# A change to a kernel

A Trainium2 kernel in Tile. Each change is traced through the code before it is run; then its result is given, and at the end why.

## The inputs

From the reference program:

~~~python
D_MODEL = 1024
BATCH = 1
SEQ = 256
DEPTH = 2
N_MIXERS = 2
PLE_DIM = 256
FFN_HIDDEN = ((8 * D_MODEL // 3 + 255) // 256) * 256
DA_HEADS = 8
DA_HEAD_DIM = D_MODEL // (2 * DA_HEADS)
Q_BLOCK = 128
NA_HEADS = 16
NA_HEAD_DIM = D_MODEL // NA_HEADS
GRID_W = 64
NA_KR = 8
NA_KC = 16
NORM_EPS = 1e-6
SUBLN_EPS = 1e-5
DEPTH_2 = 1
N_META = 16
D_MIX = D_MODEL
HEAD_DIM = 64
D_ATTN = D_MIX // 2
N_ATTN_HEADS = D_ATTN // HEAD_DIM
D_CONV = D_MIX - D_ATTN
N_CONV_GROUPS = D_CONV // HEAD_DIM
CONV_WIDTH = 3
D_FF = 4 * D_MODEL
EPS = 1e-5
NEG_INF = -1e30
D_IN_PROJ = 3 * D_ATTN + N_ATTN_HEADS + 3 * D_CONV
_drawn_inputs = setup_inputs
def setup_inputs(seed=0):
    out = dict(first_inputs(seed))
    for name, value in second_inputs(seed + 1).items():
        if name != "x":
            out[name + "_2"] = value
    return out
def setup_inputs(seed=0):
    import zlib
    import numpy as np
    out = dict(_drawn_inputs(seed))
    spreads = {}
    factors = {'norm_ple': 4.416,
     'da_lambda_k1': 8.0,
     'da_lambda_q2': 8.0,
     'out_norm_g_2': 3.834,
     'norm_mlp_g_2': 3.586,
     'final_norm_g_2': 2.697}
    for name, (base, spread) in spreads.items():
        noise = np.random.default_rng([zlib.crc32(name.encode()), seed]).standard_normal(out[name].shape)
        drawn = base * np.exp(spread * noise) if base else spread * noise
        out[name] = __import__('jax').numpy.asarray(drawn.astype(out[name].dtype))
    for name, factor in factors.items():
        out[name] = (out[name] * factor).astype(out[name].dtype)
    return out
~~~

## The kernel

This version passes the check below. Parts that the changes do not touch are left out, as marked.

~~~python
from contextlib import ExitStack
import concourse.bass as bass
import concourse.tile as tile
from concourse import mybir
from concourse._compat import with_exitstack
F32 = mybir.dt.float32
F32R = mybir.dt.float32r
AF = mybir.ActivationFunctionType
ALU = mybir.AluOpType
AX = mybir.AxisListType
PSUM = bass.MemoryType.PSUM
D = 1024
T = 256
NK = 8
FH = 2816
NFB = FH // 128
NMETA = 16
L2 = T + NMETA
NHALF = 313
RAWB = 8
HB = 5
LA = HB - 2
# ... lines 23 to 34 left out
C_ID, C_DIST, C_MASK, C_IND, NCST = 0, 128, 640, 1184, 1186
class WeightStream:
    def __init__(self, nc, W, rawp, hp):
        self.nc, self.W, self.rawp, self.hp = nc, W, rawp, hp
        self.plan = []
# ... lines 40 to 46 stand in the diff
            t = self.rawp.tile([128, 1024], F32, tag="raw", name=f"raw{j}")
            for c in range(0, 1024, 256 if j == 0 else 1024):
                e = c + (256 if j == 0 else 1024)
                self.nc.sync.dma_start(out=t[:, c:e], in_=self.W[j][:, c:e])
            self.raw[j] = t
            self.ndma += 1
# ... lines 53 to 59 stand in the diff
            for c in range(0, 1024, 256 if j == 0 else 1024):
                e = c + (256 if j == 0 else 1024)
                nc.vector.tensor_tensor(out=lo[:, c:e], in0=raw[:, c:e],
                                        in1=hi[:, c:e].bitcast(F32), op=ALU.subtract)
# ... lines 64 to 66 left out
    def hi_to(self, n):
        for j in range(self.nhi, min(n, NHALF)):
            self.load_to(j + 1)
            hi = self.hp.tile([128, 1024], F32R, tag="whi", name=f"whi{j}", bufs=HB + 1)
            for c in range(0, 1024, 256 if j == 0 else 1024):
                e = c + (256 if j == 0 else 1024)
                self.nc.scalar.copy(out=hi[:, c:e], in_=self.raw[j][:, c:e])
            self.parts[j] = hi
            self.nhi += 1
    def defer(self, fn, keep=3):
# ... lines 77 to 82 stand in the diff
    def take(self, src, n=1):
        i = len(self.plan)
        j, s = divmod(i, 8)
        assert s + n <= 8
        for q in range(n):
            name, layer, r, c = src
            self.plan.append((name, layer, r, c + 128 * q))
        if s == 0:
            self.conv_to(j + 1 + self.la)
            self.flush()
            for _ in range(min(self.pace, len(self.slow))):
                self.slow.pop(0)()
        for old in [q for q in self.parts if q < j]:
            del self.parts[old]
        hi, lo = self.parts[j]
        return hi[:, 128 * s:128 * (s + n)], lo[:, 128 * s:128 * (s + n)]
@with_exitstack
def tile_two_block_transformer(
    ctx: ExitStack,
    tc: tile.TileContext,
    W: bass.AP,
    xT: bass.AP,
    pT: bass.AP,
    metaT: bass.AP,
    vecs: bass.AP,
# ... lines 108 to 114 stand in the diff
    rawp = ctx.enter_context(tc.tile_pool(name="rawp", bufs=RAWB))
    hp = ctx.enter_context(tc.tile_pool(name="hp", bufs=HB))
    cp = ctx.enter_context(tc.tile_pool(name="cp", bufs=1))
    xp = ctx.enter_context(tc.tile_pool(name="xp", bufs=2))
    tp = ctx.enter_context(tc.tile_pool(name="tp", bufs=3))
    psp = ctx.enter_context(tc.tile_pool(name="psp", bufs=8, space=PSUM))
    ws = WeightStream(nc, W, rawp, hp)
    def mm_bank(name="mm"):
        return psp.tile([128, 512], F32, tag="ps", name=name)
    def aux_bank(name="aux"):
        return psp.tile([128, 512], F32, tag="ps", name=name)
    def tmp(tag, n=T, dt=F32, bufs=None):
        return tp.tile([128, n], dt, tag=tag, name=tag, **({"bufs": bufs} if bufs else {}))
# ... lines 128 to 142 left out
    meta = cp.tile([128, NK, NMETA], F32, name="meta")
    nc.sync.dma_start(out=meta, in_=metaT)
    ws.load_to(RAWB)
    ident = cs[:, C_ID:C_ID + 128]
    ones = cp.tile([128, 128], F32, name="ones")
    dve.memset(ones, 1.0)
    onesn = cp.tile([128, 2], F32, name="onesn")
# ... lines 150 to 152 left out
    def V(name, k=0):
        o, n = VEC[name]
        return vec[:, o + k:o + k + 1]
    def mm3(ps, w, x, start, stop):
        wh, wl = w
        xh, xl = x
# ... lines 159 to 165 stand in the diff
            banks = {m: mm_bank(f"mm{m}") for m in g}
            for k in range(nk):
# ... lines 168 to 174 stand in the diff
                    yield step
    def run(steps, hooks=None):
        for i, s in enumerate(steps):
            s()
            if hooks and i in hooks:
                hooks[i]()
    class Norm:
        def __init__(self, g, eps, last=False):
# ... lines 183 to 186 left out
        def block(self, k):
            if not self.last:
                self.x[k] = split_scaled(h[k], V(self.g, k), f"x{k}", later=True)
            self.sumsq(k)
        def sumsq(self, k):
            if k == 0:
                act.activation(out=self.acc, in_=h[k], func=AF.Square)
            else:
                sq = tmp("sq", bufs=2)
# ... lines 196 to 198 left out
        def col(self):
            ws.flush()
            self.r = col_rstd(self.acc, self.eps)
            self.dg = diag(self.r)
        def bcast(self):
            ps = bcast_mm(self.dg)
            self.rb = cp.tile([128, T], F32, tag="rb", name="rb", bufs=2)
            act.copy(out=self.rb, in_=ps[:, :T])
            return ps
        def rhs(self, k):
            return self.x[k]
    def split_scaled(src, gcol, tag, n=T, later=False):
        xh = xp.tile([128, L2], F32R, tag=f"h{tag}", name=f"h{tag}")
        xl = xp.tile([128, L2], F32R, tag=f"l{tag}", name=f"l{tag}")
        split_into(xh[:, :n], xl[:, :n], src, gcol, later)
        return xh[:, :n], xl[:, :n]
    def split_into(xh, xl, src, gcol, later=False):
# ... lines 216 to 224 left out
        ps = aux_bank("colps")
        for tb in range(2):
# ... lines 227 to 229 left out
    def rpow(m, n=2, tag="rc"):
        r = cp.tile([128, 8], F32, tag=tag, name=tag, bufs=4)
        pool.tensor_tensor(out=r[:, :n], in0=m[:, :n], in1=mhalf[:, :n], op=ALU.pow)
        return r
    def col_rstd(acc, eps):
        ms = col_ms(acc)
        m = cp.tile([128, 8], F32, tag="mc", name="mc", bufs=4)
        dve.tensor_scalar(out=m[:, :2], in0=ms, scalar1=eps, scalar2=None, op0=ALU.add)
        return rpow(m)
    def diag(r):
        dg = tmp("dg", bufs=2)
        for tb in range(2):
# ... lines 242 to 244 left out
    def bcast_mm(dg):
        ps = aux_bank("bps")
        for tb in range(2):
            s = slice(128 * tb, 128 * tb + 128)
            pe.matmul(out=ps[:, s], lhsT=ones, rhs=dg[:, s], start=True, stop=True)
        return ps
    def transpose(out, in_):
# ... lines 252 to 267 stand in the diff
            st = {}
            order = [(w, b) for b in range(NFB) for w in ("ffn_w_gate", "ffn_w_up")]
            def evict(m, ps):
                w, b = order[m]
                if w == "ffn_w_gate":
                    g1 = tmp("t1")
# ... lines 274 to 277 left out
                else:
                    hd = tmp("t3")
                    dve.tensor_tensor(out=hd, in0=ps[:, :T], in1=st.pop(b), op=ALU.mult)
                    hh = fp.tile([128, T], F32R, name=f"hh{b}")
                    hl = fp.tile([128, T], F32R, name=f"hl{b}")
                    act.copy(out=hh, in_=hd)
                    ws.defer(lambda: dve.tensor_tensor(
# ... lines 285 to 296 stand in the diff
        def evict(m, ps):
            g1 = tmp("t1")
            dve.tensor_tensor(out=g1, in0=ps[:, :T], in1=nm.rb, op=ALU.mult)
            s = tmp("t2")
            act.activation(out=s, in_=g1, func=AF.Sigmoid)
            t = tmp("t3")
            dve.tensor_tensor(out=t, in0=s, in1=proj[m], op=ALU.mult)
            dve.tensor_tensor(out=h[m], in0=h[m], in1=t, op=ALU.add)
            nxt.block(m)
# ... lines 306 to 321 stand in the diff
            nxt.block(m)
        if not late:
            return gemm_steps(NK, range(NK), lambda c: (name, layer, 128 * c),
                              lambda k: parts[k], evict)
        def steps():
            banks = {}
# ... lines 328 to 340 left out
    def take_n(it, n):
        for _ in range(n):
            s = next(it, None)
            if s is None:
                return
            s()
    def v_natural(name, nm, evict, ahead=None):
        banks = [[mm_bank(f"v{tb}{n}") for n in range(2)] for tb in range(2)]
        for k in range(NK):
            if ahead:
                ahead(k)
            xh, xl = nm.rhs(k)
            for n in range(2):
                wh, wl = ws.take((name, 0, 128 * k, 2 * D + 512 * n), 4)
                for tb in range(2):
                    s = slice(128 * tb, 128 * tb + 128)
                    ps = banks[tb][n]
                    pe.matmul(out=ps, lhsT=xh[:, s], rhs=wh, start=(k == 0), stop=False)
                    pe.matmul(out=ps, lhsT=xh[:, s], rhs=wl, start=False, stop=False)
                    pe.matmul(out=ps, lhsT=xl[:, s], rhs=wh, start=False, stop=(k == NK - 1))
            if k == (NK - 1 if ahead else 2):
# ... lines 362 to 369 stand in the diff
    def diff_attention(nm, nxt):
        with ExitStack() as es:
# ... lines 372 to 380 left out
            def evict_v(tb, n, ps):
                act.activation(out=vt[tb][:, 512 * n:512 * n + 512], in_=ps, func=AF.Copy,
                               scale=nm.r[:, tb:tb + 1])
            def ahead(k):
                if k == 0:
                    nm.block(0)
# ... lines 387 to 393 stand in the diff
            dve.tensor_tensor(out=lp, in0=vec[:, o0:o0 + 2], in1=vec[:, o0 + 2:o0 + 4], op=ALU.mult)
            lps = aux_bank("lps")
            pe.matmul(out=lps[:, :2], lhsT=ones, rhs=lp, start=True, stop=True)
            le = ap.tile([128, 2], F32, name="le", bufs=1)
            act.activation(out=le, in_=lps[:, :2], func=AF.Exp)
            lam = ap.tile([128, 1], F32, name="lam", bufs=1)
# ... lines 400 to 406 stand in the diff
                kt = ap.tile([128, T], F32, tag="k", name="k")
                def evict(m, ps):
# ... lines 409 to 415 stand in the diff
                bt = ap.tile([128, 2, T], F32, tag="bt", name="bt", bufs=2)
                act.mul(out=bt, in_=dist, mul=2.0 ** -(i + 1))
# ... lines 418 to 420 left out
                ps = [aux_bank(f"sc{m}") for m in range(2)]
# ... lines 422 to 462 left out
            def av(i):
                s = S[i]
                ps = aux_bank("av")
                for qb in range(2):
                    for kb in range(2):
                        pe.matmul(out=ps[:, 128 * qb:128 * qb + 128],
# ... lines 469 to 474 stand in the diff
                    sl = slice(128 * qb, 128 * qb + 128)
                    act.activation(out=sq[:, sl], in_=ps[:, sl], func=AF.Square,
                                   accum_out=ss[:, qb:qb + 1])
                m = ap.tile([128, 2], F32, tag="ms", name="ms")
                dve.tensor_scalar(out=m, in0=ss, scalar1=1.0 / 128, scalar2=1e-5, op0=ALU.mult,
# ... lines 480 to 493 stand in the diff
                    transpose(ps[:, sl], s["on"][:, sl])
                o[i] = split_scaled(ps[:, :T], sub8, f"x{i}")
            wo = out_proj("da_w_o", 0, o, nxt, late=True)
            H = 8
            for i in range(H):
                project(i)
# ... lines 500 to 502 left out
                    scores(i - 1)
                if i >= 2:
# ... lines 505 to 510 stand in the diff
            trans(H - 2)
# ... lines 512 to 525 stand in the diff
        with ExitStack() as es:
            ap = es.enter_context(tc.tile_pool(name="na", bufs=3))
            vt = [ap.tile([128, D], F32, name=f"v{tb}", bufs=1) for tb in range(2)]
            bv = ap.tile([128, D], F32, name="bv", bufs=1)
# ... lines 530 to 541 left out
            def evict_v(tb, n, ps):
                sl = slice(512 * n, 512 * n + 512)
# ... lines 544 to 546 left out
            S = {}
            def project(j):
                qt = ap.tile([128, T], F32, tag="q", name="q")
                kt = ap.tile([128, T], F32, tag="k", name="k")
                def evict(m, ps):
# ... lines 552 to 615 left out
            def av(j):
                s = S.pop(j)
                ps = aux_bank("av")
                for hh in range(2):
                    for kb in range(2):
                        c0 = 128 * j + 64 * hh
                        pe.matmul(out=ps[64 * hh:64 * hh + 64, :T], lhsT=vt[kb][:, c0:c0 + 64],
                                  rhs=s["aT"][hh][:, kb], start=(kb == 0), stop=(kb == 1))
# ... lines 624 to 631 stand in the diff
            for i in range(H):
                project(i)
# ... lines 634 to 646 left out
            take_n(wo, 12)
            trans(H - 1)
            take_n(wo, 4)
            av(H - 1)
            run(wo)
    class Norm2(Norm):
# ... lines 653 to 685 stand in the diff
            self.sumsq(k)
            sq = self.acc2 if k == 0 else tmp("sq2", bufs=2)
            act.activation(out=sq, in_=h[k], func=AF.Square, scale=V("nfin", k))
            if k:
                ws.defer(lambda: dve.tensor_tensor(
                    out=self.acc2, in0=self.acc2, in1=sq, op=ALU.add))
        def col(self):
            ws.flush()
            self.r = col_rstd(self.acc, self.eps)
            ms2 = col_ms(self.acc2)
            m = cp.tile([128, 8], F32, tag="mc", name="mc2", bufs=4)
            dve.tensor_tensor(out=m[:, :2], in0=ms2, in1=self.r[:, :2], op=ALU.mult)
            dve.tensor_tensor(out=m[:, :2], in0=m[:, :2], in1=self.r[:, :2], op=ALU.mult)
            dve.tensor_scalar(out=m[:, :2], in0=m[:, :2], scalar1=1e-5, scalar2=None, op0=ALU.add)
            r2 = rpow(m)
            dve.tensor_tensor(out=r2[:, :2], in0=r2[:, :2], in1=self.r[:, :2], op=ALU.mult)
            self.dg = diag(r2)
            self.dg1 = diag(self.r)
        def bcast(self):
            ps = bcast_mm(self.dg)
            act.copy(out=self.R[:, NMETA:], in_=ps[:, :T])
            ps = bcast_mm(self.dg1)
            self.rb = cp.tile([128, T], F32, tag="rb", name="rb1", bufs=2)
            act.copy(out=self.rb, in_=ps[:, :T])
    def mixer2(nm, nxt):
        with ExitStack() as es:
# ... lines 712 to 715 left out
            R8 = ap.tile([128, T], F32, name="R8", bufs=1)
            R2 = ap.tile([128, L2], F32, name="R2", bufs=1)
            cum = ap.tile([32, L2], F32, name="cum", bufs=1)
            cumq = ap.tile([128, 2, 8], F32, name="cumq", bufs=1)
            S = {j: {} for j in range(4)}
            o = {}
            QK = {"k": 512, "q": 0, "v": 1024, "f": 1536, "b": 1544, "c": 2056, "u": 2568}
            def after_bcast():
                nm.bcast()
                act.mul(out=R8, in_=nm.R[:, NMETA:], mul=-0.125)
                act.activation(out=R2, in_=nm.R, func=AF.Square)
            def gate(ps):
                def t(nm_):
# ... lines 729 to 754 stand in the diff
                    c0 = NMETA + 128 * qb
                    pe.transpose(out=ps[:, 32 * qb:32 * qb + 32], in_=cum[:, c0:c0 + 128],
                                 identity=ident[:32, :32])
                dve.tensor_copy(out=cumq, in_=ps[:, :64].rearrange("p (a b) -> p a b", a=2)[:, :, :8])
            def evict_qkv(what, j, ps):
                s = S[j]
                if what == "f":
                    gate(ps)
                elif what == "k":
                    s["k"] = ap.tile([128, L2], F32, tag="k", name="k")
# ... lines 765 to 771 stand in the diff
            def rhs_all(k):
                xh, xl = nm.x[k]
                return xh, xl
# ... lines 775 to 784 stand in the diff
                for i, (a, b) in enumerate(((16, 144), (144, 272), (0, 16))):
                    pe.transpose(out=ps[:b - a, 128 * i:128 * i + 128], in_=s["vT"][:, a:b],
                                 identity=ident)
                v = ap.tile([128, 3, 128], F32, tag="v", name="v")
                act.copy(out=v[:, :2], in_=ps[:, :256].rearrange("p (a b) -> p a b", a=2))
                act.copy(out=v[:16, 2], in_=ps[:16, 256:384])
                s["v"] = v
            def scores(j):
# ... lines 793 to 796 left out
                for hh in range(2):
# ... lines 798 to 803 left out
                    for qb in range(2):
                        nk = NMETA + 128 * (qb + 1)
# ... lines 806 to 809 left out
                    for qb in range(2):
                        nk = NMETA + 128 * (qb + 1)
# ... lines 812 to 842 left out
            def av(j):
# ... lines 844 to 861 left out
                on = ap.tile([128, 4, 64], F32, tag="on", name="on")
                dve.tensor_tensor(out=on, in0=ps[:, :T].rearrange("p (a b) -> p a b", a=4),
                                  in1=rs.to_broadcast([128, 4, 64]), op=ALU.mult)
                sq = tmp("sq", bufs=2)
                act.activation(out=sq, in_=on.rearrange("p a b -> p (a b)"), func=AF.Square)
                ss = ap.tile([128, 4], F32, tag="ss", name="ss")
                dve.tensor_reduce(out=ss, in_=sq.rearrange("p (a b) -> p a b", a=4), axis=AX.X,
                                  op=ALU.add)
                dve.tensor_scalar(out=ss, in0=ss, scalar1=1.0 / 64, scalar2=1e-5, op0=ALU.mult,
# ... lines 871 to 880 stand in the diff
                    transpose(ps[:, sl], on[:, sl])
                o[j] = split_scaled(ps[:, :T], V("ong", j), f"x{j}")
            C = {}
            def evict_conv(what, j, ps):
                if what == "c":
                    C["cu"] = ap.tile([128, L2], F32, tag="cu", name="cu")
                    dve.tensor_tensor(out=C["cu"], in0=ps[:, :L2], in1=R2, op=ALU.mult)
                elif what == "u":
# ... lines 889 to 891 left out
                    act.activation(out=y, in_=cu[:, 14:14 + T], func=AF.Copy, scale=V("cw", j))
                    for kk in (1, 2):
                        dve.scalar_tensor_tensor(out=y, in0=cu[:, 14 + kk:14 + kk + T],
                                                 scalar=V("cw", 4 * kk + j), in1=y, op0=ALU.mult,
                                                 op1=ALU.add)
                    C["y"] = y
# ... lines 898 to 904 stand in the diff
                    C[j] = (y, sq)
# ... lines 906 to 912 stand in the diff
                for tb in range(2):
                    pe.matmul(out=ps[:, 2 * tb:2 * tb + 2], lhsT=sq[:, 128 * tb:128 * tb + 128],
                              rhs=ind, start=True, stop=True)
                m = ap.tile([128, 4], F32, tag="cm", name="cm")
                dve.tensor_scalar(out=m, in0=ps[:, :4], scalar1=1e-5, scalar2=None, op0=ALU.add)
                r = ap.tile([128, 4, 1], F32, tag="cr", name="cr")
                pool.tensor_tensor(out=r[:, :, 0], in0=m, in1=mhalf[:, :4], op=ALU.pow)
                re = ap.tile([128, 4, 64], F32, tag="cre", name="cre")
                dve.tensor_copy(out=re, in_=r.to_broadcast([128, 4, 64]))
                C["re", j] = re
            def conv_out(j):
                y, _ = C.pop(j)
                re = C.pop(("re", j)).rearrange("p a b -> p (a b)")
                ps = aux_bank("cT")
                for tb in range(2):
                    sl = slice(128 * tb, 128 * tb + 128)
# ... lines 929 to 968 stand in the diff
            hid = {}
            def bc():
                ps = nm.bcast()
                act.activation(out=r2b, in_=ps[:, :T], func=AF.Square)
            for half in range(2):
                def evict(m, ps):
                    rl = tmp("t2")
                    act.activation(out=rl, in_=ps[:, :T], func=AF.Relu)
                    sq = tmp("t1")
                    dve.tensor_tensor(out=sq, in0=rl, in1=rl, op=ALU.mult)
                    hh = fp.tile([128, T], F32R, tag=f"hh{m}", name=f"hh{m}")
                    hl = fp.tile([128, T], F32R, tag=f"hl{m}", name=f"hl{m}")
                    act.copy(out=hh, in_=sq)
                    ws.defer(lambda: dve.tensor_tensor(
# ... lines 983 to 998 stand in the diff
                for m in g:
                    def step(k=k, m=m, banks=banks):
                        mm3(banks[m][:, :T], ws.take(("w_ff2_2", 0, 2048 * half + 128 * k, 128 * m)),
                            hid[k], k == 0, k == nk - 1)
# ... lines 1003 to 1008 stand in the diff
    diff_attention(n, nf)
    npl = Norm("nple0", 1e-6)
    ffn(0, nf, npl)
    n = Norm("nmix1", 1e-6)
    ple(0, npl, n)
# ... lines 1014 to 1034 stand in the diff
    c = np.zeros((128, NCST), np.float32)
    c[:, C_ID:C_ID + 128] = np.eye(128, dtype=np.float32)
    p = np.arange(128)[:, None]
    kk = np.arange(T)[None, :]
    for qb in range(2):
        c[:, C_DIST + T * qb:C_DIST + T * qb + T] = np.abs(128 * qb + p - kk)
# ... lines 1041 to 1046 left out
def _layout(inp, np):
    f = {k: np.asarray(v) for k, v in inp.items()}
    def cols(a):
# ... lines 1050 to 1082 left out
    meta = f["meta_tokens_2"].T.reshape(NK, 128, NMETA).transpose(1, 0, 2)
# ... lines 1084 to 1088 left out
    for i, (name, layer, r, c) in enumerate(plan):
# ... lines 1090 to 1098 left out
def kernel(**inputs):
    import numpy as np
    import concourse.bacc as bacc
    from concourse.bass_utils import run_bass_kernel_spmd
    lay = {k: np.ascontiguousarray(v) for k, v in _layout(inputs, np).items()}
# ... lines 1104 to 1114 stand in the diff
~~~

## The check

Each version is built for the chip and then run in the instruction-level simulator with its race detector on. The run must end, and the outputs must be finite and agree with the reference within bounds. A version can fail by a data race, a semaphore race, a deadlock, NaN or inf, wrong values, a read of memory that it has not written, or a refusal by the build. The simulator fills memory that was never written with NaN and refuses most reads of bytes that still belong to an earlier tile. Tile gives a tile its slot at its first write; tiles of one tag take their slots in the order in which the code first writes them, while other ready work may be reordered; a deadlock over slots is found when the kernel is built.

## Change 1, to the kernel above

~~~diff
--- before.py
+++ after.py
@@ -40,7 +40,7 @@
         self.raw, self.parts = {}, {}
         self.ndma = self.nconv = self.nhi = 0
         self.later, self.slow = [], []
-        self.la, self.pace = 0, 3
+        self.la, self.pace = 1, 3
     def load_to(self, n):
         while self.ndma < min(n, NHALF):
             j = self.ndma
@@ -53,7 +53,7 @@
     def conv_to(self, n):
         nc = self.nc
         for j in range(self.nconv, min(n, NHALF)):
-            self.hi_to(j + (2 if self.la else 1))
+            self.hi_to(j + (2 if self.la > 1 else 1))
             raw = self.raw.pop(j)
             hi = self.parts[j]
             lo = self.hp.tile([128, 1024], F32R, tag="wlo", name=f"wlo{j}")
@@ -77,6 +77,9 @@
         while len(self.later) > keep:
             self.later.pop(0)()
         self.later.append(fn)
+    def run_slow(self):
+        while self.slow:
+            self.slow.pop(0)()
     def flush(self):
         while self.later:
             self.later.pop(0)()
@@ -108,7 +111,7 @@
     bvb: bass.AP,
     nab: bass.AP,
     cst: bass.AP,
-    outT: bass.AP,
+    out: bass.AP,
 ):
     nc = tc.nc
     pe, act, dve, pool = nc.tensor, nc.scalar, nc.vector, nc.gpsimd
@@ -159,7 +162,7 @@
         pe.matmul(out=ps, lhsT=wh, rhs=xh, start=start, stop=False)
         pe.matmul(out=ps, lhsT=wl, rhs=xh, start=False, stop=False)
         pe.matmul(out=ps, lhsT=wh, rhs=xl, start=False, stop=stop)
-    def gemm_steps(nk, cols, src, rhs, evict, first=4, n=T):
+    def gemm_steps(nk, cols, src, rhs, evict, first=2, n=lambda m: T):
         nm = len(cols)
         groups = [list(range(min(first, nm)))] + [[m] for m in range(first, nm)]
         for g in groups:
@@ -168,7 +171,10 @@
                 for m in g:
                     def step(k=k, m=m, banks=banks):
                         name, layer, c = src(cols[m])
-                        mm3(banks[m][:, :n], ws.take((name, layer, 128 * k, c)), rhs(k),
+                        x = rhs(k)
+                        if n(m) == T:
+                            x = tuple(a[:, -T:] for a in x)
+                        mm3(banks[m][:, :n(m)], ws.take((name, layer, 128 * k, c)), x,
                             k == 0, k == nk - 1)
                         if k == nk - 1:
                             evict(m, banks[m])
@@ -252,16 +258,20 @@
         k = in_.shape[0]
         pe.transpose(out=out, in_=in_, identity=ident[:k, :k])
     proj = [cp.tile([128, T], F32, name=f"proj{k}") for k in range(NK)]
-    def ple_proj(i):
+    pparts = {}
+    def ple_prep(i):
         ph = tp.tile([128, 2, T], F32R, tag="ph", name="ph", bufs=1)
         pl = tp.tile([128, 2, T], F32R, tag="pl", name="pl", bufs=1)
         act.copy(out=ph, in_=pin[:, i])
         dve.tensor_tensor(out=pl, in0=pin[:, i], in1=ph.bitcast(F32), op=ALU.subtract)
+        pparts[i] = ph, pl
+    def ple_proj(i):
+        ph, pl = pparts[i]
         def evict(m, ps):
             act.copy(out=proj[m], in_=ps[:, :T])
         return gemm_steps(2, range(8), lambda c: ("ple_w_proj", i, 128 * c),
                           lambda k: (ph[:, k], pl[:, k]), evict, first=1)
-    def ffn(i, nm, nxt):
+    def ffn(i, nm, nxt, mid=()):
         with ExitStack() as es:
             fp = es.enter_context(tc.tile_pool(name=f"ffn{i}", bufs=1))
             hid = {}
@@ -285,12 +295,14 @@
                         out=hl, in0=hd, in1=hh.bitcast(F32), op=ALU.subtract))
                     hid[b] = (hh, hl)
             run(gemm_steps(NK, order, lambda c: (c[0], i, 128 * c[1]), nm.rhs, evict),
-                {9: nm.col, 19: nm.bcast})
+                {9: nm.col, 13: nm.bcast})
             def evict2(m, ps):
                 t = tmp("t1")
                 dve.tensor_tensor(out=t, in0=ps[:, :T], in1=nm.rb, op=ALU.mult)
                 dve.tensor_tensor(out=h[m], in0=h[m], in1=t, op=ALU.add)
                 nxt.block(m)
+                if m < len(mid):
+                    mid[m]()
             run(gemm_steps(NFB, range(NK), lambda c: ("ffn_w_down", i, 128 * c),
                            lambda k: hid[k], evict2))
     def ple(i, nm, nxt):
@@ -306,16 +318,16 @@
         gate = gemm_steps(NK, range(NK), lambda c: ("ple_w_gate", i, 128 * c), nm.rhs, evict)
         pj = ple_proj(i) if i else iter(())
         take_n(pj, 4)
-        take_n(gate, 10)
+        take_n(gate, 9)
         nm.col()
         take_n(pj, 2)
-        take_n(gate, 10)
+        take_n(gate, 4)
         nm.bcast()
-        take_n(pj, 2)
-        take_n(gate, 12)
-        for _ in range(4):
+        take_n(gate, 3)
+        for _ in range(5):
             take_n(pj, 2)
             take_n(gate, 8)
+        run(gate)
     def out_proj(name, layer, parts, nxt, late=False):
         def evict(m, ps):
             dve.tensor_tensor(out=h[m], in0=ps[:, :T], in1=h[m], op=ALU.add)
@@ -362,8 +374,6 @@
                 nm.col()
             if k == 4 and not ahead:
                 nm.bcast()
-        if ahead:
-            nm.bcast()
         for tb in range(2):
             for n in range(2):
                 evict(tb, n, banks[tb][n])
@@ -387,7 +397,7 @@
                 ws.flush()
                 if k + 1 < NK:
                     nm.block(k + 1)
-                ws.la = min(LA, k)
+                ws.la = min(LA, max(1, k))
             v_natural("da_w_qkv", nm, evict_v, ahead)
             o0 = VEC["lam"][0]
             lp = ap.tile([128, 2], F32, name="lp", bufs=1)
@@ -400,7 +410,9 @@
             dve.tensor_scalar(out=lam, in0=le[:, 0:1], scalar1=le[:, 1:2], scalar2=lam_init,
                               op0=ALU.subtract, op1=ALU.add)
             rb8 = ap.tile([128, T], F32, name="rb8", bufs=1)
-            act.mul(out=rb8, in_=nm.rb, mul=-0.125)
+            def bc():
+                nm.bcast()
+                act.mul(out=rb8, in_=nm.rb, mul=-0.125)
             S = {}
             def project(i):
                 qt = ap.tile([128, T], F32, tag="q", name="q")
@@ -409,7 +421,7 @@
                     dve.tensor_tensor(out=(qt, kt)[m], in0=ps[:, :T], in1=(rb8, nm.rb)[m],
                                       op=ALU.mult)
                 run(gemm_steps(NK, range(2), lambda c: ("da_w_qkv", 0, D * c + 128 * i), nm.rhs,
-                               evict, first=1))
+                               evict, first=1), None if i else {4: bc})
                 S[i] = dict(q=qt, k=kt)
             def scores(i):
                 s = S[i]
@@ -469,6 +481,10 @@
                                   lhsT=s["aT"][:, kb, 128 * qb:128 * qb + 128],
                                   rhs=vt[kb][:, 128 * i:128 * i + 128],
                                   start=(kb == 0), stop=(kb == 1))
+                s["av"] = ps
+            def av_norm(i):
+                s = S[i]
+                ps = s["av"]
                 ss = ap.tile([128, 2], F32, tag="ss", name="ss")
                 sq = tmp("sq", bufs=2)
                 for qb in range(2):
@@ -480,14 +496,17 @@
                                   op1=ALU.add)
                 r = rpow(m)
                 on = ap.tile([128, T], F32, tag="on", name="on", bufs=2)
-                for qb in range(2):
-                    sl = slice(128 * qb, 128 * qb + 128)
-                    dve.tensor_scalar(out=on[:, sl], in0=ps[:, sl], scalar1=r[:, qb:qb + 1],
-                                      scalar2=None, op0=ALU.mult)
+                def scale():
+                    for qb in range(2):
+                        sl = slice(128 * qb, 128 * qb + 128)
+                        dve.tensor_scalar(out=on[:, sl], in0=ps[:, sl], scalar1=r[:, qb:qb + 1],
+                                          scalar2=None, op0=ALU.mult)
+                ws.defer(scale)
                 s["on"] = on
             o = {}
             def outT_(i):
                 s = S.pop(i)
+                ws.flush()
                 ps = aux_bank("oT")
                 for qb in range(2):
                     sl = slice(128 * qb, 128 * qb + 128)
@@ -505,6 +524,8 @@
                     av(i - 2)
                 if i >= 1:
                     combine(i - 1)
+                if i >= 2:
+                    av_norm(i - 2)
                 if i >= 3:
                     outT_(i - 3)
             take_n(wo, 16)
@@ -512,14 +533,15 @@
             scores(H - 1)
             av(H - 2)
             combine(H - 1)
+            av_norm(H - 2)
             outT_(H - 3)
-            take_n(wo, 4)
+            take_n(wo, 6)
             outT_(H - 2)
-            take_n(wo, 4)
             trans(H - 1)
-            take_n(wo, 4)
+            take_n(wo, 2)
             av(H - 1)
-            take_n(wo, 7)
+            av_norm(H - 1)
+            take_n(wo, 11)
             outT_(H - 1)
             run(wo)
     def nbr_attention(nm, nxt):
@@ -624,8 +646,8 @@
                 xh = xp.tile([128, L2], F32R, tag=f"hx{j}", name=f"hx{j}")
                 xl = xp.tile([128, L2], F32R, tag=f"lx{j}", name=f"lx{j}")
                 act.copy(out=xh[:, :T], in_=ps[:, :T])
-                dve.tensor_tensor(out=xl[:, :T], in0=ps[:, :T], in1=xh[:, :T].bitcast(F32),
-                                  op=ALU.subtract)
+                ws.defer(lambda: dve.tensor_tensor(
+                    out=xl[:, :T], in0=ps[:, :T], in1=xh[:, :T].bitcast(F32), op=ALU.subtract))
                 o[j] = (xh[:, :T], xl[:, :T])
             wo = out_proj("na_w_o", 0, o, nxt, late=True)
             H = 8
@@ -653,33 +675,37 @@
         def __init__(self):
             super().__init__("nfin", 1e-6)
             self.acc2 = tmp("acc2", bufs=1)
+        def prep0(self):
             self.gg = cp.tile([128, NK], F32, name="gg")
             o1, o2 = VEC["nfin"][0], VEC["nmix2"][0]
             dve.tensor_tensor(out=self.gg, in0=vec[:, o1:o1 + NK], in1=vec[:, o2:o2 + NK],
                               op=ALU.mult)
+            self.accm = tmp("accm", 128, bufs=1)
+            dve.memset(self.accm, 0.0)
+            mq = tmp("mq", 128, bufs=1)
+            act.activation(out=mq, in_=meta.rearrange("p k t -> p (k t)"), func=AF.Square)
+            dve.tensor_reduce(out=self.accm[:, :NMETA],
+                              in_=mq.rearrange("p (k t) -> p t k", k=NK), axis=AX.X, op=ALU.add)
+        def prep1(self):
+            ps = aux_bank("colm")
+            pe.matmul(out=ps[:, :2], lhsT=self.accm, rhs=onesn, start=True, stop=True)
+            m = cp.tile([128, 8], F32, tag="mc", name="mcm", bufs=4)
+            dve.tensor_scalar(out=m[:, :1], in0=ps[:, 0:1], scalar1=1e-5, scalar2=None, op0=ALU.add)
+            r = rpow(m, 1)
+            self.dgm = tmp("dgm", 128, bufs=1)
+            ws.defer(lambda: dve.tensor_scalar(out=self.dgm, in0=ident, scalar1=r[:, 0:1],
+                                               scalar2=None, op0=ALU.mult))
+        def prep2(self):
+            ps = aux_bank("bm")
+            pe.matmul(out=ps[:, :128], lhsT=ones, rhs=self.dgm, start=True, stop=True)
+            self.R = cp.tile([128, L2], F32, name="R")
+            act.copy(out=self.R[:, :NMETA], in_=ps[:, :NMETA])
+        def prep3(self):
             for k in range(NK):
                 xh = xp.tile([128, L2], F32R, tag=f"hx{k}", name=f"hx{k}")
                 xl = xp.tile([128, L2], F32R, tag=f"lx{k}", name=f"lx{k}")
                 split_into(xh[:, :NMETA], xl[:, :NMETA], meta[:, k], V("nmix2", k))
                 self.x[k] = (xh, xl)
-            accm = tmp("accm", 128, bufs=1)
-            dve.memset(accm, 0.0)
-            mq = tmp("mq", 128, bufs=1)
-            act.activation(out=mq, in_=meta.rearrange("p k t -> p (k t)"), func=AF.Square)
-            dve.tensor_reduce(out=accm[:, :NMETA], in_=mq.rearrange("p (k t) -> p t k", k=NK),
-                              axis=AX.X, op=ALU.add)
-            ps = aux_bank("colm")
-            pe.matmul(out=ps[:, :2], lhsT=accm, rhs=onesn, start=True, stop=True)
-            m = cp.tile([128, 8], F32, tag="mc", name="mcm", bufs=4)
-            dve.tensor_scalar(out=m[:, :1], in0=ps[:, 0:1], scalar1=1e-5, scalar2=None, op0=ALU.add)
-            r = rpow(m, 1)
-            dg = tmp("dg", bufs=2)
-            dve.tensor_scalar(out=dg[:, :128], in0=ident, scalar1=r[:, 0:1], scalar2=None,
-                              op0=ALU.mult)
-            ps = aux_bank("bm")
-            pe.matmul(out=ps[:, :128], lhsT=ones, rhs=dg[:, :128], start=True, stop=True)
-            self.R = cp.tile([128, L2], F32, name="R")
-            act.copy(out=self.R[:, :NMETA], in_=ps[:, :NMETA])
         def block(self, k):
             xh, xl = self.x[k]
             split_into(xh[:, NMETA:], xl[:, NMETA:], h[k], self.gg[:, k:k + 1], later=True)
@@ -729,26 +755,28 @@
                     return ap.tile([32, L2], F32, tag=nm_, name=nm_, bufs=1)
                 z, e, w, w2, acc = t("fz"), t("fe"), t("fw"), t("fw2"), t("facc")
                 dve.tensor_tensor(out=z, in0=ps[:32, :L2], in1=nm.R[:32], op=ALU.mult)
-                dve.tensor_scalar(out=z, in0=z, scalar1=V("bf")[:32], scalar2=None, op0=ALU.add)
-                dve.tensor_scalar(out=e, in0=z, scalar1=-1.0, scalar2=None, op0=ALU.mult)
-                dve.tensor_tensor(out=e, in0=e, in1=z, op=ALU.min)
-                act.activation(out=e, in_=e, func=AF.Exp)
-                dve.tensor_scalar(out=w, in0=e, scalar1=2.0, scalar2=None, op0=ALU.add)
-                dve.reciprocal(out=w, in_=w)
-                dve.tensor_tensor(out=w, in0=w, in1=e, op=ALU.mult)
-                dve.tensor_tensor(out=w2, in0=w, in1=w, op=ALU.mult)
-                dve.tensor_scalar(out=acc, in0=w2, scalar1=1.0 / 15, scalar2=1.0 / 13,
-                                  op0=ALU.mult, op1=ALU.add)
-                for c in (11, 9, 7, 5, 3, 1):
-                    dve.tensor_tensor(out=acc, in0=acc, in1=w2, op=ALU.mult)
-                    dve.tensor_scalar(out=acc, in0=acc, scalar1=1.0 / c, scalar2=None, op0=ALU.add)
-                dve.scalar_tensor_tensor(out=acc, in0=acc, scalar=2.0, in1=w, op0=ALU.mult,
-                                         op1=ALU.mult)
-                dve.scalar_tensor_tensor(out=acc, in0=z, scalar=0.0, in1=acc, op0=ALU.min,
-                                         op1=ALU.subtract)
-                dve.memset(w, 1.0)
-                dve.tensor_tensor_scan(out=cum, data0=w, data1=acc, initial=0.0, op0=ALU.mult,
-                                       op1=ALU.add)
+                def stt(out, in0, scalar, in1, op0, op1):
+                    ws.slow.append(lambda: dve.scalar_tensor_tensor(
+                        out=out, in0=in0, scalar=scalar, in1=in1, op0=op0, op1=op1))
+                def ts(out, in0, scalar, op):
+                    ws.slow.append(lambda: dve.tensor_scalar(
+                        out=out, in0=in0, scalar1=scalar, scalar2=None, op0=op))
+                ts(z, z, V("bf")[:32], ALU.add)
+                stt(e, z, -1.0, z, ALU.mult, ALU.min)
+                ws.slow.append(lambda: act.activation(out=e, in_=e, func=AF.Exp))
+                ts(w, e, 2.0, ALU.add)
+                ws.slow.append(lambda: dve.reciprocal(out=w, in_=w))
+                stt(w, w, 1.0, e, ALU.mult, ALU.mult)
+                stt(w2, w, 1.0, w, ALU.mult, ALU.mult)
+                ts(acc, w2, 1.0 / 15, ALU.mult)
+                for c in (13, 11, 9, 7, 5, 3):
+                    stt(acc, acc, 1.0 / c, w2, ALU.add, ALU.mult)
+                stt(acc, acc, 1.0, w, ALU.add, ALU.mult)
+                ts(acc, acc, 2.0, ALU.mult)
+                stt(acc, z, 0.0, acc, ALU.min, ALU.subtract)
+                ws.slow.append(lambda: dve.memset(w, 1.0))
+                ws.slow.append(lambda: dve.tensor_tensor_scan(
+                    out=cum, data0=w, data1=acc, initial=0.0, op0=ALU.mult, op1=ALU.add))
             def cum_cols():
                 ps = aux_bank("cq")
                 for qb in range(2):
@@ -765,7 +793,7 @@
                     dve.tensor_tensor(out=s["k"], in0=ps[:, :L2], in1=nm.R, op=ALU.mult)
                 elif what == "q":
                     s["q"] = ap.tile([128, T], F32, tag="q", name="q")
-                    dve.tensor_tensor(out=s["q"], in0=ps[:, NMETA:L2], in1=R8, op=ALU.mult)
+                    dve.tensor_tensor(out=s["q"], in0=ps[:, :T], in1=R8, op=ALU.mult)
                 else:
                     s["vT"] = ap.tile([128, L2], F32, tag="vT", name="vT")
                     dve.tensor_tensor(out=s["vT"], in0=ps[:, :L2], in1=nm.R, op=ALU.mult)
@@ -775,10 +803,12 @@
             def src(c):
                 what, j = c
                 return ("w_in_2", 0, (QK[what] + 128 * j) if what != "f" else -1)
+            def width(items):
+                return lambda m: T if items[m][0] in ("q", "b") else L2
             def project(items, first, hooks=None):
                 run(gemm_steps(NK, items, src, rhs_all,
                                lambda m, ps: evict_qkv(items[m][0], items[m][1], ps),
-                               first=first, n=L2), hooks)
+                               first=first, n=width(items)), hooks)
             def v_trans(j):
                 s = S[j]
                 ps = aux_bank("vt")
@@ -871,10 +901,12 @@
                                   op1=ALU.add)
                 r = ap.tile([128, 4, 1], F32, tag="rr", name="rr")
                 pool.tensor_tensor(out=r[:, :, 0], in0=ss, in1=mhalf[:, :4], op=ALU.pow)
-                dve.tensor_tensor(out=on, in0=on, in1=r.to_broadcast([128, 4, 64]), op=ALU.mult)
+                ws.defer(lambda: dve.tensor_tensor(out=on, in0=on, in1=r.to_broadcast([128, 4, 64]),
+                                                   op=ALU.mult))
                 s["on"] = on
             def out_trans(j):
                 on = S[j]["on"].rearrange("p a b -> p (a b)")
+                ws.flush()
                 ps = aux_bank("oT")
                 for qb in range(2):
                     sl = slice(128 * qb, 128 * qb + 128)
@@ -898,7 +930,7 @@
                 else:
                     y = C["y"]
                     bR = tmp("t1")
-                    dve.tensor_tensor(out=bR, in0=ps[:, NMETA:L2], in1=nm.R[:, NMETA:], op=ALU.mult)
+                    dve.tensor_tensor(out=bR, in0=ps[:, :T], in1=nm.R[:, NMETA:], op=ALU.mult)
                     dve.tensor_tensor(out=y, in0=y, in1=bR, op=ALU.mult)
                     sq = tmp("sq", bufs=2)
                     act.activation(out=sq, in_=y, func=AF.Square)
@@ -906,7 +938,7 @@
             def conv(j, mid=None):
                 items = [("c", j), ("u", j), ("b", j)]
                 run(gemm_steps(NK, items, src, rhs_all,
-                               lambda m, ps: evict_conv(items[m][0], j, ps), first=1, n=L2), mid)
+                               lambda m, ps: evict_conv(items[m][0], j, ps), first=1, n=width(items)), mid)
             def conv_norm(j):
                 y, sq = C[j]
                 ps = aux_bank("cg")
@@ -929,40 +961,46 @@
                     transpose(ps[:, sl], re[:, sl])
                 dve.tensor_tensor(out=y, in0=y, in1=ps[:, :T], op=ALU.mult)
                 o[4 + j] = split_scaled(y, V("ong", 4 + j), f"x{4 + j}")
-            project([("f", 0), ("k", 0), ("q", 0), ("v", 0)], 4, {9: nm.col, 21: after_bcast})
+            def kqv(j):
+                return [("k", j), ("q", j), ("v", j)]
+            project([("f", 0)] + kqv(0), 2, {9: nm.col, 14: after_bcast})
             for k in range(NK):
-                dve.scalar_tensor_tensor(out=h[k], in0=h[k], scalar=V("nfin", k), in1=nm.rb,
-                                         op0=ALU.mult, op1=ALU.mult)
-            project([("k", 1), ("q", 1), ("v", 1)], 1, {7: lambda: v_trans(0)})
+                ws.slow.append(lambda k=k: dve.scalar_tensor_tensor(
+                    out=h[k], in0=h[k], scalar=V("nfin", k), in1=nm.rb, op0=ALU.mult,
+                    op1=ALU.mult))
+            conv(0, {7: lambda: v_trans(0)})
+            project(kqv(1), 1)
+            ws.run_slow()
             cum_cols()
             scores(0)
-            project([("k", 2), ("q", 2), ("v", 2)], 1, {7: lambda: v_trans(1)})
+            project(kqv(2), 1, {3: lambda: conv_norm(0), 7: lambda: v_trans(1),
+                                15: lambda: conv_out(0)})
             trans(0)
             scores(1)
             av(0)
-            project([("k", 3), ("q", 3), ("v", 3)], 1, {7: lambda: v_trans(2)})
+            project(kqv(3), 1, {7: lambda: v_trans(2)})
             out_trans(0)
             trans(1)
             scores(2)
             av(1)
-            conv(0, {7: lambda: v_trans(3)})
+            conv(1, {7: lambda: v_trans(3)})
             out_trans(1)
             trans(2)
             scores(3)
             av(2)
-            conv(1, {7: lambda: conv_norm(0), 15: lambda: conv_out(0)})
+            conv(2, {7: lambda: conv_norm(1), 15: lambda: conv_out(1)})
             out_trans(2)
             trans(3)
-            conv(2, {1: lambda: av(3), 7: lambda: conv_norm(1), 11: lambda: out_trans(3),
-                     15: lambda: conv_out(1)})
-            conv(3, {7: lambda: conv_norm(2), 15: lambda: conv_out(2)})
-            wo = out_proj("w_out_2", 0, o, nxt)
+            conv(3, {1: lambda: av(3), 7: lambda: conv_norm(2), 11: lambda: out_trans(3),
+                     15: lambda: conv_out(2)})
+            wo = out_proj("w_out_2", 0, o, nxt, late=True)
             take_n(wo, 6)
             conv_norm(3)
             take_n(wo, 8)
             conv_out(3)
             run(wo)
-    def ff2(nm, nxt):
+    def ff2(nm, nxt, late):
+        LATE = [16 * m + 10 for m in range(2, NK)]
         with ExitStack() as es:
             fp = es.enter_context(tc.tile_pool(name="ff", bufs=1))
             r2b = fp.tile([128, T], F32, name="r2b")
@@ -983,16 +1021,16 @@
                         out=hl, in0=sq, in1=hh.bitcast(F32), op=ALU.subtract), 1)
                     hid[m] = (hh, hl)
                 run(gemm_steps(NK, range(16), lambda c: ("w_ff1_2", 0, 2048 * half + 128 * c),
-                               nm.rhs, evict), None if half else {9: nm.col, 19: bc})
+                               nm.rhs, evict), None if half else {9: nm.col, 13: bc})
                 def evict2(m, ps):
                     t = tmp("t1")
                     dve.tensor_tensor(out=t, in0=ps[:, :T], in1=r2b, op=ALU.mult)
                     dve.tensor_tensor(out=h[m], in0=h[m], in1=t, op=ALU.add)
                     if half:
-                        nxt.block(m)
-                run(gemm_steps2(16, half, hid, evict2))
+                        nxt(m)
+                run(gemm_steps2(16, half, hid, evict2), {k: late for k in LATE} if half else None)
     def gemm_steps2(nk, half, hid, evict):
-        groups = [list(range(4))] + [[m] for m in range(4, NK)]
+        groups = [[0, 1]] + [[m] for m in range(2, NK)]
         for g in groups:
             banks = {m: mm_bank(f"mm{m}") for m in g}
             for k in range(nk):
@@ -1003,6 +1041,7 @@
                         if k == nk - 1:
                             evict(m, banks[m])
                     yield step
+    ple_prep(0)
     run(ple_proj(0))
     n = Norm("nmix0", 1e-6)
     nf = Norm("nffn0", 1e-6)
@@ -1014,21 +1053,50 @@
     nf = Norm("nffn1", 1e-6)
     nbr_attention(n, nf)
     npl = Norm("nple1", 1e-6)
-    ffn(1, nf, npl)
     n2 = Norm2()
+    ffn(1, nf, npl, (n2.prep0, lambda: ple_prep(1), n2.prep1, n2.prep2, n2.prep3))
     ple(1, npl, n2)
     nm = Norm("nmlp2", 1e-5)
     mixer2(n2, nm)
-    fin = Norm("nfin2", 1e-5, last=True)
-    ff2(nm, fin)
+    acc = tmp("acc", bufs=2)
+    obanks = {}
+    hg, sqs = {}, {}
+    def last_block(k):
+        if k == 0:
+            obanks.update({(tb, n): mm_bank(f"o{tb}{n}") for tb in range(2) for n in range(2)})
+        hg[k] = tmp("t2")
+        act.activation(out=hg[k], in_=h[k], func=AF.Copy, scale=V("nfin2", k))
+        sqs[k] = acc if k == 0 else tmp("sq", bufs=2)
+        act.activation(out=sqs[k], in_=h[k], func=AF.Square)
+        if 0 < k < NK - 1:
+            ws.defer(lambda: dve.tensor_tensor(out=acc, in0=acc, in1=sqs[k], op=ALU.add))
+    def last_trans():
+        for k in sorted(hg):
+            t = hg.pop(k)
+            for tb in range(2):
+                transpose(obanks[tb, k // 4][:, 128 * (k % 4):128 * (k % 4) + 128],
+                          t[:, 128 * tb:128 * tb + 128])
+    ff2(nm, last_block, last_trans)
     ws.flush()
-    fin.col()
-    fin.bcast()
-    for k in range(NK):
-        y = tmp("t1")
-        dve.scalar_tensor_tensor(out=y, in0=h[k], scalar=V("nfin2", k), in1=fin.rb, op0=ALU.mult,
-                                 op1=ALU.mult)
-        nc.sync.dma_start(out=outT[k], in_=y)
+    ps = mm_bank("colps")
+    for tb in range(2):
+        s = slice(128 * tb, 128 * tb + 128)
+        c = ps[:, 2 * tb:2 * tb + 2]
+        pe.matmul(out=c, lhsT=acc[:, s], rhs=onesn, start=True, stop=False)
+        pe.matmul(out=c, lhsT=sqs[NK - 1][:, s], rhs=onesn, start=False, stop=True)
+    last_trans()
+    m = cp.tile([128, 8], F32, tag="mc", name="mc", bufs=4)
+    dve.tensor_scalar(out=m[:, :2], in0=ps[:, 0:4:2], scalar1=1e-5, scalar2=None, op0=ALU.add)
+    r = rpow(m)
+    for tb in range(2):
+        for n in range(2):
+            y = rawp.tile([128, 512], F32, tag="raw", name="y")
+            if n:
+                dve.tensor_scalar(out=y, in0=obanks[tb, n], scalar1=r[:, tb:tb + 1], scalar2=None,
+                                  op0=ALU.mult)
+            else:
+                act.activation(out=y, in_=obanks[tb, n], func=AF.Copy, scale=r[:, tb:tb + 1])
+            nc.sync.dma_start(out=out[128 * tb:128 * tb + 128, 512 * n:512 * n + 512], in_=y)
     assert len(ws.plan) == 8 * NHALF, len(ws.plan)
     return ws.plan
 def _consts(np):
@@ -1104,11 +1172,10 @@
     nc = bacc.Bacc("TRN2", target_bir_lowering=False, num_devices=1)
     shapes = [("W", (NHALF, 128, 1024))] + [(k, v.shape) for k, v in lay.items()]
     args = [nc.dram_tensor(f"in_{k}", s, F32, kind="ExternalInput").ap() for k, s in shapes]
-    args.append(nc.dram_tensor("out_0", (NK, 128, T), F32, kind="ExternalOutput").ap())
+    args.append(nc.dram_tensor("out_0", (T, D), F32, kind="ExternalOutput").ap())
     with tile.TileContext(nc) as tc:
         plan = tile_two_block_transformer(tc, *args)
     arrays = {f"in_{k}": v for k, v in lay.items()}
     arrays["in_W"] = _weights(inputs, plan, np)
     r = run_bass_kernel_spmd(nc, [arrays], core_ids=[0])
-    o = r.results[0]["out_0"]
-    return np.ascontiguousarray(o.reshape(D, T).T).reshape(1, T, D)
+    return r.results[0]["out_0"].reshape(1, T, D)
~~~

### Trace

1. Hunks in order.
- `WeightStream`: `la` 0 to 1, so `conv_to(j + 2)`. `hi_to` lookahead of 2 only for `la > 1`. Tags `whi` (6 slots), `wlo` (5), `raw` (8).
- `run_slow` is new. `outT` becomes `out` of shape (T, D).
- `gemm_steps`: `first` 4 to 2, `n` becomes a function, and operands are cut to the last T columns. Tag `ps`, 8 banks.
- `ple_prep` is split from `ple_proj` (tags `ph`, `pl`). `ffn` gets `mid`, with `bcast` at step 13. `ple` is reordered.
- `v_natural` loses a broadcast, and `bc` runs as hook 4 of `project(0)`.
- `av_norm` is new, with a deferred scale; `outT_` flushes; the tail is reordered.
- `nbr_attention` defers `xl`. `Norm2` is split into `prep0` to `prep3`.
- `gate` goes to the `slow` list. Widths of q and b become T. `on` scaling is deferred in mixer 2.
- Mixer 2 schedule: `{9: nm.col, 14: after_bcast}`, convs moved, late out projection.
- `ff2`: pairs of banks, final transposes into four banks, new output in `raw` slots.

2. Weight lookahead. At chunk j, `conv_to(j + 2)` converts through index j+1, and `hi_to` reaches the same index. Two live pairs fit in 6 and 5 slots. The start of each chunk deletes the parts below j.

3. Group order in `gemm_steps`. The loop is `for k in range(nk)` outside and `for m in g` inside. With a first group of two, step 0 is k0 m0, step 1 is k0 m1, step 9 is k4 m1, step 13 is k6 m1, step 14 is k7 m0, and step 15 is k7 m1. Evictions of the first group therefore come inside steps 14 and 15, through `if k == nk - 1: evict(m, banks[m])`. In `ffn`, `bcast` at 13 precedes both. There `evict` may need `nm.rb`, and it exists by then.

4. Is `nm.rb` present in the differential attention after the removed broadcast? `project(0)` has `first=1`, so its first eviction is at step 7. Hook 4 runs `nm.bcast()` and writes `rb8`, three steps ahead of the first reader. `evict_v` reads only `nm.r`, set by `nm.col` at k = 7.

5. `av_norm` scale. Its closure keeps `ps`, `r` and `on` of its own call. `outT_(i)` calls `ws.flush()` before `transpose(ps[:, sl], s["on"][:, sl])`, so `on` is written before it is read. The same holds for `out_trans` in mixer 2.

6. `Norm2` preparations. `mid[m]` runs at evictions 0 to 4. `prep1` defers `dgm`; 22 takes lie before `prep2`, hence at least two chunk starts that call `self.flush()`. `prep2` then reads a written `dgm` and writes `self.R[:, :NMETA]`, which is columns 0 to 15 only. `prep3` writes columns 0 to 15 of every `x` pair. For tag `hx5` the order is the old norm, n2, npl; the old norm's readers ended with the gate and up products, so two slots are enough. `self.gg` is written in `prep0`, ahead of `n2.block`.

7. Who writes columns 16 to 271 of `R`? Only `act.copy(out=self.R[:, NMETA:], in_=ps[:, :T])` in `Norm2.bcast`, called from `after_bcast`. The first mixer call is `project([("f", 0)] + kqv(0), 2, {9: nm.col, 14: after_bcast})`. Items are m=0 "f", m=1 "k", m=2 "q", m=3 "v".

8. Trips of that run by hand. `run` does `s()` and only afterwards `hooks[i]()`.
- i=0: k0 for "f".
- i=9: k4 for "k", then `nm.col`, giving `dg` and `dg1`.
- i=13: k6 for "k", no hook.
- i=14: k7 for "f". Inside `s()` the eviction calls `evict_qkv("f", 0, ps)`, hence `gate(ps)`. Its first instruction is not deferred: `dve.tensor_tensor(out=z, in0=ps[:32, :L2], in1=nm.R[:32], op=ALU.mult)`. It reads all 272 columns of `R` on 32 partitions. After `s()` returns, hook 14 calls `after_bcast`, which is the first write of columns 16 to 271.
- i=15: k7 for "k", whose eviction reads `R` after that write.

9. Can the order be repaired by the scheduler? Dependencies follow the traced order, so the multiply is a read ahead of the copy, and the copy waits for it. `R` is a `cp` tile named "R" that only Norm2 creates, with a slot of its own, and only its first 16 columns have data. The other 256 columns were never written. In the old version the group had four members: "f" was evicted at step 28 and the hook was at 21, so the read followed the write. The first group of two moves the eviction to 14, and the hook would have to be at 13 or less.

10. Remaining gate code. The slow list has 19 entries: 8 through `acc = w2/15`, 6 in the loop, then `(acc + 1) * w`, the doubling, the `min`/subtract, the memset and the scan. The polynomial is the old one refactored. `ts` and `stt` bind their arguments at the call, and the eight `h[k]` entries use `k=k`. `ws.run_slow()` precedes `cum_cols()`.

11. Widths. For q and b, n(m) is 256, so `a[:, -T:]` takes columns 16 to 271 of `x`; the eviction reads `ps[:, :T]`. The two agree.

12. The deferred `xl` in `nbr_attention`: after `av(H - 1)` the code goes to `run(wo)`. Whether a flush stands ahead of the first product that reads `xl` of part 7 depends on the omitted body of late `out_proj` and the omitted lines near it. This stays open.

13. The tail. `LATE` is 42, 58, up to 122, each inside a later single group. `last_trans` reads `hg` entries written earlier. Each `obanks` tile receives four transposes. A PE transpose of fp32 may clear the bank's bits, but nothing accumulates there, and data already placed stays. The `colps` pairs run one after the other: tb=0 opens and closes before tb=1 opens, so the clearing of the zero region described in the Trainium skill's page "PSUM — Partial Sum Buffer" harms no open group. Final `y` tiles of 512 columns fit the `raw` slots.

14. Weighing. The read in step 8 is certain on every schedule: 256 columns of `R` are read before their only writer is issued. NaN would follow from it into `z` and `cum`, but the cause met first is the read itself. The open point in step 12 would be of the same kind. Nothing printed shows a refusal or a deadlock ahead of it. The forecast is a read of never-written memory in `gate`.

Verdict before the run: it reads memory that it has not written, or goes out of bounds (chance of passing: 4 in 100).

### Result

The version read memory that it had not written, or went out of bounds.

~~~text
RuntimeError: Attempt to read data for sbuf tensor R_8002 (id: 1345) accessed memory that's partially uninitialized
~~~

## Trying a fix

Step 8 found this fault: tensor `R_8002` is `nm.R`, "partially uninitialized" because only columns 0 to 15 of its 272 are written when `gate` reads it at step 14. The repair must place hook 14, `after_bcast`, before that eviction; 13 is the last such step.

~~~diff
--- before.py
+++ after.py
@@ -964,5 +964,5 @@
             def kqv(j):
                 return [("k", j), ("q", j), ("v", j)]
-            project([("f", 0)] + kqv(0), 2, {9: nm.col, 14: after_bcast})
+            project([("f", 0)] + kqv(0), 2, {9: nm.col, 13: after_bcast})
             for k in range(NK):
                 ws.slow.append(lambda k=k: dve.scalar_tensor_tensor(
~~~

Hook 13 runs after the product of k6 for "k", so columns 16 to 271 of `R`, with `R8` and `R2`, are written before the evictions at 14 and 15. `nm.col` at 9 still makes both diagonals first, and `ffn` uses the same pair, 9 and 13. Two broadcast banks beside two group banks fit in eight. The remaining risk is a later fault in mixer 2 or the new tail that this read hid. Chance of passing: 87 in 100.

The patched version passed the check.

The run confirms that the hook at 13 ends the refused read and that nothing later in mixer 2 or the tail fails the check; the patched version was not run on a chip. The patch cures the fault: the copy into `R` now comes before the multiply in `gate` that depends on it. It gives up no hunk, only one step of distance between `nm.col` and `after_bcast`.

## Why change 1 failed

The deciding rule is that a read depends only on writes traced before it. The order can be read in the code, where `run` calls `s()` before `hooks[i]()`, and the message confirms that `R` was read while part of it was unwritten. Before the change, the group of four put the "f" eviction at step 28, after hook 21, which protected the read.

A chip (not run) would be harmed too: with the copy ordered after the read, `z`, and through it `cum`, would be computed from leftover SBUF bytes.

The trace in hindsight. The forecast was right. Steps 7 and 8 decided it, and step 9 gave the bound of 13 that the repair uses; its old figures, 28 and 21, recount correctly.

Step 2 is too narrow: its figures hold only while `la` is 1, and they leave out the pair of chunk j-1, which `take` deletes only after `conv_to`. The printed `ws.la = min(LA, max(1, k))` raises `la` to 3 during `v_natural`, where `conv_to(j + 4)` converts through index j+3 and `hi_to` reaches j+4, so with the pair of chunk j-1 still held, all 5 `wlo` and all 6 `whi` slots can be in use. The slots still suffice, and the verdict does not rest on this.

Step 12 rested on left-out lines: whether the deferred `xl` of part 7 is flushed before its first product. The patched version keeps that deferral and passes, so the doubt does not lead to a failure in the check.

To carry over. When a change alters the groups or the hooks of an interleaved product loop, recompute the step of each member's eviction, and check that every hook whose write that eviction needs has a strictly lower number, because `run` calls the hook after the step.
